# A change to a kernel

A Trainium2 kernel in raw Bass. Each change is traced through the code before it is run; then its result is given, and at the end why.

## The inputs

From the reference program:

~~~python
D_MODEL = 1024
BATCH = 1
SEQ = 256
DEPTH = 2
GRID_W = 64
CTX_LEN = 256
N_HEADS = 8
N_KV_HEADS = 2
HEAD_DIM = 128
Q_PER_KV = N_HEADS // N_KV_HEADS
ROPE_THETA = 10000.0
Q_BLOCK = 128
GLA_HEADS = 4
GLA_DK = D_MODEL // 2 // GLA_HEADS
GLA_DV = D_MODEL // GLA_HEADS
GLA_RANK = 16
GLA_TAU = 16.0
GLA_CHUNK = 64
CONV_CH = D_MODEL
CONV_WIDTH = 31
D_FF = -(-8 * D_MODEL // (3 * 256)) * 256
ALPHA = (2.0 * DEPTH) ** 0.25
BETA = (8.0 * DEPTH) ** -0.25
NORM_EPS = 1e-6
ATT_Q = N_HEADS * HEAD_DIM
ATT_KV = N_KV_HEADS * HEAD_DIM
GLA_K = GLA_HEADS * GLA_DK
GLA_V = GLA_HEADS * GLA_DV
N_BRANCH = 3
MEM_SPLITS = (ATT_KV, ATT_KV, GLA_K, GLA_V, 2 * GLA_RANK)
REST_SPLITS = (ATT_Q, GLA_K, GLA_V, 2 * CONV_CH, N_BRANCH * D_MODEL)
MEM_COLS = sum(MEM_SPLITS)
IN_COLS = MEM_COLS + sum(REST_SPLITS)
D_MIX = D_MODEL
N_MIXERS = 4
D_GROUP = D_MIX // N_MIXERS
MLA_HEADS = 4
MLA_Q_RANK = D_MODEL // 4
MLA_KV_RANK = D_MODEL // 8
MLA_NOPE = 64
MLA_ROPE = 32
CONV_WIDTH_2 = 3
def setup_inputs(seed=0):
    out = dict(first_inputs(seed))
    for name, value in second_inputs(seed + 1).items():
        if name != "x":
            out[name + "_2"] = value
    return out
def setup_inputs(seed=0):
    import zlib
    import numpy as np
    out = dict(_drawn_inputs(seed))
    spreads = {}
    factors = {'ctx': 4.276,
     'c_ctx': 3.286,
     'b_ada': 3.908,
     'q_norm': 38.585,
     'k_norm': 40.969,
     'gla_w_a2': 8.0,
     'gla_b_a': 5.518,
     'gla_norm': 58.639,
     'conv_b_dw': 8.0,
     'conv_ln_g': 35.425,
     'conv_ln_b': 30.262,
     'mla_q_norm_2': 3.652}
    for name, (base, spread) in spreads.items():
        noise = np.random.default_rng([zlib.crc32(name.encode()), seed]).standard_normal(out[name].shape)
        drawn = base * np.exp(spread * noise) if base else spread * noise
        out[name] = jnp.asarray(drawn.astype(out[name].dtype))
    for name, factor in factors.items():
        out[name] = (out[name] * factor).astype(out[name].dtype)
    return out
~~~

## The kernel

This version passes the check below. Parts that the changes do not touch are left out, as marked.

~~~python
import concourse.bass as bass
import numpy as np
from concourse import mybir
from concourse.alu_op_type import AluOpType as ALU
from contextlib import ExitStack
P = 128
D = 1024
KC = D // P
S = 256
QT = S // P
CTX, LAT = 0, 1
DEPTH = 2
EPS = 1e-6
ALPHA = (2.0 * DEPTH) ** 0.25
HEADS, KVH, DH = 8, 2, 128
GH, GDK, GDV, RANK, TAU = 4, 128, 256, 16, 16.0
TAPS = 31
PAD = TAPS // 2
FF = 2816
FC = FF // P
HALF = FC // 2
# ... lines 22 to 30 left out
TILES = 8
SLOTS = 3
ADA_COLS = 256
ADA_CHUNKS = ADA_COLS // P
ADA_GROUPS = 6 * D // ADA_COLS
ADA_LOADS = KC * ADA_CHUNKS // TILES
# ... lines 37 to 43 stand in the diff
                  ("conv_w", 8 * TAPS)):
    VEC1[_name] = sum(n for _, n in VEC1.values()), _n
N_VEC1 = sum(n for _, n in VEC1.values())
# ... lines 47 to 61 left out
GLR = 32 + RANK
# ... lines 63 to 67 left out
    def up(self, name, k=1):
        self.of[name] = self.of.get(name, 0) + k
        return self.of[name]
    def at(self, name):
        return self.of.get(name, 0)
def spread(units, steps):
    return [[u for k, u in enumerate(units) if k * steps // len(units) == j] for j in range(steps)]
def attention_fill(l, s):
    units = [("qg", c) for c in range(GH)] + [("glr", 0)] + [("vg", c) for c in range(GH)]
# ... lines 77 to 79 left out
def gla_fill(l, s):
    units = [("cy", c) for c in range(KC)]
    if s == LAT:
        units += [("r", c) for c in range(KC)]
    if l == 0:
        groups = [(0, g) for g in range(16, ADA_GROUPS)] + [(1, g) for g in range(4)] if s == CTX else [(1, g) for g in range(14, ADA_GROUPS)]
        units += [("ada", g) for g in groups]
# ... lines 87 to 94 stand in the diff
    U8 = mybir.dt.uint8
    ACT = mybir.ActivationFunctionType
    AXX = mybir.AxisListType.X
    with ExitStack() as ctx:
# ... lines 99 to 106 left out
        h_hi = sb("h_hi", [P, KC, S], F32R)
        h_lo = sb("h_lo", [P, KC, S], F32R)
# ... lines 109 to 141 left out
        Q = view(arena1, 0, HEADS, S)
        K = view(arena1, 2048, KVH, 2 * S)
        V = view(arena1, 3072, 2 * QT, KVH * DH)
        state = view(arena1, 4096, 2, GH, GDV)
        KG = view(arena1, 6144, GH, S)
# ... lines 147 to 149 left out
        CV = view(arena2, KC * (S + 2 * PAD), KC, S)
        W = CV
# ... lines 152 to 154 left out
        glr = view(arena2, pt_at + 8 * S, S)
        assert pt_at + 9 * S <= 8192
        Z = view(arena2, 0, 2 * GH, S)
        DL = view(arena2, 0, 2, GH, S)
        B = view(arena2, 2048, 2 * GH, S)
        A = view(arena2, 4096, GH, QT, S)
# ... lines 161 to 163 left out
        osq = view(arena2, 0, KC, S)
        hsq = view(arena1, 7168, KVH + HEADS, S)
# ... lines 166 to 200 left out
        aux = [ctx.enter_context(nc.psum_tensor(f"aux{i}", [P, 512], F32)) for i in range(4)]
# ... lines 202 to 220 left out
        sems = {name: sem(name) for name in NAMES}
        block = ctx.enter_context(nc.Block())
        class Place:
            def __init__(self):
                self.n = Tally()
# ... lines 226 to 231 stand in the diff
                    return base
                return self.turn * PER_HALF[name] + base
            def up(self, name, k=1):
                return self.value(name, self.n.up(name, k))
            def now(self, name):
                return self.value(name, self.n.at(name))
# ... lines 238 to 245 left out
            def leave(self):
                self.turn = None
                for name, k in PER_HALF.items():
                    if self.n.at(name) != self.start.get(name, 0):
                        assert self.n.at(name) - self.start.get(name, 0) == k, (name, self.n.at(name) - self.start.get(name, 0), k)
# ... lines 251 to 256 stand in the diff
            sp.dma_start(cvec[:, :, :], cvec_in).then_inc(sems["c_landed"], 16)
# ... lines 258 to 266 left out
            with sp.Fori(1, LOADS // SLOTS) as i:
                for s in range(SLOTS):
                    sp.wait_ge(sems["lo_ready"], i * SLOTS + (s + 1 - SLOTS))
# ... lines 270 to 275 left out
        def _(pool):
# ... lines 277 to 282 left out
        def _(pe):
            at = Place()
            n = at.n
            def weight(tiles=1):
                t = at.tile
                at.tile += tiles
                load, k = divmod(t, TILES)
                if k == 0:
                    pe.wait_ge(sems["lo_ready"], at.value("lo_ready", load + 1))
                cols = slice(k * P, (k + tiles) * P)
                return w_hi[:, load % SLOTS, cols], w_lo[:, load % SLOTS, cols], k == 0 and load > 0
            def used(mm, first):
                if first:
                    mm.then_inc(sems["w_used"], 1)
            def bank():
                c = n.up("lin_done")
                if c > 4:
                    pe.wait_ge(sems["lin_evac"], at.value("lin_evac", c - 4))
                return at.next_bank()
            def done(mm):
                mm.then_inc(sems["lin_done"], 1)
            def dense(hi, lo, ready=None, kcs=KC):
                o = bank()[:, 0:S]
                for k in range(kcs):
                    whi, wlo, first = weight()
                    if ready:
                        pe.wait_ge(sems[ready[0]], at.value(ready[0], ready[1] + k + 1))
                    used(pe.matmul(o, whi, hi[:, k, :], start=k == 0, stop=False), first)
# ... lines 311 to 316 stand in the diff
                    whi, wlo, first = weight(2)
                    for tt, o in enumerate(banks):
                        xhi, xlo = h_hi[:, k, tt * P:(tt + 1) * P], h_lo[:, k, tt * P:(tt + 1) * P]
# ... lines 320 to 326 left out
            def ada(group):
                o = bank()
                for k in range(KC):
                    whi, wlo, first = weight(ADA_CHUNKS)
# ... lines 331 to 336 left out
                pe.wait_ge(sems["lin_evac"], at.value("lin_evac", rows_moved))
                for c in range(ADA_CHUNKS):
                    mm = pe.matmul(o[:, 2 * c:2 * c + 2], mod_rows[:, b, c * P:(c + 1) * P], c1("pair")[0:4, :], start=True, stop=True)
# ... lines 340 to 346 stand in the diff
                elif kind == "vg":
                    token_major()
                elif kind == "glr":
                    o = bank()
                    for k in range(KC):
                        a = (l * KC + k) * GLR
                        pe.matmul(o[0:GLR, 0:S], wglr_hi[:, a:a + GLR], h_hi[:, k, :], start=k == 0, stop=False)
                        pe.matmul(o[0:GLR, 0:S], wglr_hi[:, a:a + GLR], h_lo[:, k, :], start=False, stop=False)
                        mm = pe.matmul(o[0:GLR, 0:S], wglr_lo[:, a:a + GLR], h_hi[:, k, :], start=False, stop=k == KC - 1)
                    done(mm)
                else:
                    ada(c)
# ... lines 359 to 437 left out
            def feed_forward(x):
                h0 = n.at("h_ready") - KC
                with pe.Fori(0, 2) as i:
# ... lines 441 to 448 stand in the diff
                        dense(s_hi, s_lo, ("s_ready", s0) if c == 0 else None, kcs=HALF)
                    n.up("r_ready", KC)
                    at.leave()
                for c in range(KC if x is not None else 0):
# ... lines 453 to 459 stand in the diff
                        d, h = divmod(2 * j + k, GH)
# ... lines 461 to 469 stand in the diff
                            unit(l, s, u)
                        pair = [aux[2 * (j % 2)], aux[2 * (j % 2) + 1]]
                        if j < STEPS - 1:
                            pe.wait_ge(sems["lev_ready"], at.up("lev_ready"))
                        if j >= 2:
                            pe.wait_ge(sems["a_copied"], at.value("a_copied", a0 + j - 1))
# ... lines 476 to 502 left out
                    pe.wait_ge(sems["lin_evac"], at.value("lin_evac", n.at("lin_done")))
# ... lines 504 to 526 left out
            for l in range(DEPTH):
                for s in (CTX, LAT):
                    full = l == 0 or s == LAT
                    x = X[:, :, s * S:(s + 1) * S]
                    ready = "h_ready", n.at("h_ready")
                    layernorm(x)
                    if l == 0 and s == CTX:
                        pe.wait_ge(sems["c_ready"], at.up("c_ready", 2))
                        for g in range(ADA_FIRST):
                            ada((0, g))
# ... lines 537 to 554 stand in the diff
                    for j in range(len(heads)):
                        if j >= 2:
                            pe.wait_ge(sems["qk_normed"], at.value("qk_normed", q0 + j - 1))
                        spread_row(aux[1 + j % 2][:, 0:S], heads[j][1]).then_inc(sems["spread_done"], 1)
                        if s == LAT and j >= 1:
                            rotate(heads, j - 1, q0, r0)
                    if s == LAT:
                        rotate(heads, len(heads) - 1, q0, r0)
                        n.up("qk_ready", len(heads))
                        pe.wait_ge(sems["qk_ready"], at.value("qk_ready", n.at("qk_ready")))
                    n.up("qk_normed", len(heads))
                    pe.wait_ge(sems["qk_normed"], at.value("qk_normed", n.at("qk_normed")))
                    if full:
# ... lines 568 to 580 left out
                        for c in range(KC):
                            dense(h_hi, h_lo)
                            dense(s_hi, s_lo)
                            if c == 3:
                                variance(osq)
# ... lines 586 to 594 stand in the diff
                        continue
                    pe.wait_ge(sems["sq_ready"], at.up("sq_ready"))
                    head_rows([("head256", c // 2, osq[:, c, :]) for c in range(KC)])
                    first = KC if s == CTX else 0
# ... lines 599 to 606 left out
                    ready = "s_ready", n.at("s_ready")
# ... lines 608 to 610 left out
                    ready = "h_ready", n.at("h_ready")
# ... lines 612 to 621 left out
            for l in range(DEPTH):
# ... lines 623 to 630 stand in the diff
                    if c == 3:
# ... lines 632 to 661 left out
                pe.wait_ge(sems["lin_evac"], at.value("lin_evac", n.at("lin_done")))
# ... lines 663 to 691 left out
                ready = "s_ready", n.at("s_ready")
# ... lines 693 to 701 left out
        def _(act):
            at = Place()
            n = at.n
            def split_to(load):
                while at.split < load:
                    m = at.split
                    at.split += 1
# ... lines 709 to 726 stand in the diff
            def root(b, rows=P, slot=0):
# ... lines 728 to 735 stand in the diff
                    n.up("sq_ready")
            def high_parts(shift=None):
                for c in range(KC):
                    act.wait_ge(sems["t_ready"], at.up("t_ready"))
                    act.activation(h_hi[:, c, :], W[:, c, :], ACT.Identity if shift else ACT.Copy,
                                                   bias=shift(c) if shift else 0.0).then_inc(sems["hi_part"], 1)
# ... lines 742 to 794 left out
            def attention(items, scale, p_tile, pt_tile, high, fill, run):
                def soft(j):
# ... lines 797 to 803 left out
                    src = aux[j % 2] if scale is not None else w2["scores"][:, j % 2, :]
                    for g in range(groups):
                        ins = act.activation(p_tile[:, j % 2, g * w:(g + 1) * w], src[:, g * w:(g + 1) * w], ACT.Exp,
# ... lines 807 to 814 left out
                def move_output(j):
                    groups, place, _, rows = items[j]
# ... lines 817 to 832 left out
            def ada(l, group):
                b = at.n.of.get("ada", 0) % 2
                at.n.up("ada")
                o = arrived(ADA_CHUNKS * KC)
                moved(act.activation(mod_rows[:, b, :], o[0:4, 0:ADA_COLS], ACT.Copy))
                o = arrived(0)
# ... lines 839 to 851 stand in the diff
                    buffered(c, "m_ready") if c else n.up("m_ready", KC)
                    moved(act.activation(y_buf[:, c % 2, :], o[:, 0:S], ACT.Copy))
                elif kind == "r":
                    moved(act.activation(rbuf[:, c, :], arrived()[:, 0:S], ACT.Copy))
# ... lines 856 to 862 stand in the diff
                    o = arrived(0)
                    for k in range(2):
                        ins = act.activation(Z[:, 2 * j + k, :], o[:, k * S:(k + 1) * S], ACT.Identity,
                                             bias=v1(l, "gla_b_a", 2 * j + k))
                    moved(ins)
# ... lines 868 to 878 stand in the diff
                            act.activation(DL[:, j % 2], DL[:, j % 2], ACT.Exp, scale=1.0 / TAU).then_inc(sems["lev_exp"], 1)
                            n.up("lev_exp")
                        for u in fill[j + 1]:
                            unit(l, u)
                act.wait_ge(sems["hat_diff"], at.up("hat_diff"))
                src = DL if s == CTX else B[:, :, :].rearrange("p (d h) t -> p d h t", d=2)
                act.activation(DL[:, :, :, :], src[:, :, :, :], ACT.Exp, scale=1.0 / TAU).then_inc(sems["hat_exp"], 1)
# ... lines 886 to 895 left out
                if full:
                    act.wait_ge(sems["m_ready"], at.value("m_ready", n.at("m_ready")))
                    for h in range(GH):
                        o = arrived(0)
                        moved(act.activation(Q[:, 2 * h:2 * h + 2, :], o[:, :].rearrange("p (c t) -> p c t", c=2), ACT.Copy))
            act.wait_ge(sems["c_landed"], 16)
# ... lines 902 to 908 stand in the diff
                act.wait_ge(sems["params"], PARAMS)
                act.activation(wglr_hi[:, :], wglr[:, :], ACT.Copy).then_inc(sems["glr_split"], 1)
            for l in range(DEPTH):
                for s in (CTX, LAT):
                    full = l == 0 or s == LAT
                    x = X[:, :, s * S:(s + 1) * S]
                    modulated(l, s, 0, first_modulation if l == 0 and s == CTX else None)
                    if full:
                        n.up("y_ready", KC)
                        for c in range(KC):
                            o = arrived()
                            moved(act.activation(YP[:, c, PAD:PAD + S], o[:, 0:S], ACT.Copy))
# ... lines 921 to 943 stand in the diff
                        else:
                            items = [(1, s_hi[:, h, qt * P:(qt + 1) * P], None, (0, P)) for h in range(HEADS) for qt in range(QT)]
                        attention(items, float(DH) ** -0.5, probs, probsT, True, spread(attention_fill(l, s), len(items)),
# ... lines 947 to 949 left out
                        for c in range(KC):
                            o = arrived()
                            buffered(c, "m_ready")
# ... lines 953 to 960 stand in the diff
                            act.wait_ge(sems["t_ready"], at.up("t_ready"))
                            act.activation(CV[:, c, :], CV[:, c, :], ACT.Silu, bias=v1(l, "conv_ln_b", c)).then_inc(sems["act_step"], 1)
                            n.up("act_step")
                        cv0 = n.at("act_step") - KC
                        for c in range(KC):
                            moved(act.activation(Q[:, c, :], arrived()[:, 0:S], ACT.Sigmoid))
                            act.wait_ge(sems["act_step"], cv0 + c + 1)
# ... lines 968 to 976 stand in the diff
                    act.wait_ge(sems["lin_evac"], n.at("lin_evac"))
                    act.activation(osq[:, :, :], Q[:, :, :], ACT.Square).then_inc(sems["sq_ready"], 1)
# ... lines 979 to 983 left out
                    act.wait_ge(sems["lin_evac"], n.at("lin_evac"))
# ... lines 985 to 1009 left out
            for l in range(DEPTH):
# ... lines 1011 to 1022 left out
                act.wait_ge(sems["lin_evac"], n.at("lin_evac"))
# ... lines 1024 to 1063 left out
                rms()
                high_parts()
# ... lines 1066 to 1071 stand in the diff
            n = at.n
            def step(ins):
                ins.then_inc(sems["dve_step"], 1)
                dve.wait_ge(sems["dve_step"], at.up("dve_step"))
            def over(t, k):
                return t.unsqueeze(1).broadcast_to([t.shape[0], k, t.shape[1]])
            def inverse(b, rows=P, slot=0, name="dve_step"):
                dve.wait_ge(sems["std_ready"], at.up("std_ready"))
# ... lines 1080 to 1088 stand in the diff
                dve.wait_ge(sems["mean_done"], at.up("mean_done"))
                for p in range(0, KC, 2):
                    dve.tensor_tensor(dst[:, p:p + 2, :], src[:, p:p + 2, :], over(aux[0][:, 0:S], 2), ALU.subtract).then_inc(sems["xc_ready"], 1)
                    n.up("xc_ready")
            def scale_chunk(src, g, c):
                dve.scalar_tensor_tensor(W[:, c, :], src[:, c, :], g(c), rstd[:, :], ALU.mult, ALU.mult).then_inc(sems["t_ready"], 1)
                n.up("t_ready")
            def low_part(c, shift):
                dve.wait_ge(sems["hi_part"], at.up("hi_part"))
                hi = h_hi[:, c, :].bitcast(F32)
                if shift:
                    dve.scalar_tensor_tensor(h_lo[:, c, :], W[:, c, :], shift(c), hi, ALU.add, ALU.subtract).then_inc(sems["h_ready"], 1)
                    n.up("h_ready")
                else:
                    dve.tensor_tensor(h_lo[:, c, :], W[:, c, :], hi, ALU.subtract).then_inc(sems["h_ready"], 1)
# ... lines 1104 to 1115 left out
                dve.wait_ge(sems["xc_ready"], at.now("xc_ready"))
# ... lines 1117 to 1120 left out
                dve.wait_ge(sems["xc_ready"], at.now("xc_ready"))
# ... lines 1122 to 1138 left out
                    dve.wait_ge(sems["lin_evac"], at.up("lin_evac"))
# ... lines 1140 to 1146 left out
                        dve.wait_ge(sems["lin_evac"], at.up("lin_evac", 2))
# ... lines 1148 to 1155 left out
            CONV_PIECES, PIECE = KC // 2 * PARTS, (TAPS - 1) // PARTS
# ... lines 1157 to 1175 left out
            def attention(items, scale, p_tile, high, fill, run):
                def top(j):
                    groups, bias, sink, qk_scale, _ = items[j]
                    dve.wait_ge(sems["s_done"], at.up("s_done"))
                    st = small[:, j % 2, :]
                    src = aux[j % 2][:, :]
                    if scale is None:
                        src = w2["scores"][:, j % 2, :]
                        step(dve.scalar_tensor_tensor(src, aux[j % 2][:, :], qk_scale, bias, ALU.mult, ALU.add))
                    step(dve.reduce_max(st[:, 0:groups], src.rearrange("p (g k) -> p g k", g=groups), AXX))
                    if sink is not None:
                        dve.tensor_scalar(st[:, 2:2 + groups], st[:, 0:groups], sink, -1.0, ALU.max, ALU.mult).then_inc(sems["nb_ready"], 1)
                        n.up("nb_ready")
                    else:
                        dve.tensor_scalar(st[:, 2:2 + groups], st[:, 0:groups], -1.0 if scale is None else -scale, None, ALU.mult).then_inc(sems["nb_ready"], 1)
                        n.up("nb_ready")
                def normalise(j):
                    groups, _, sink, _, _ = items[j]
# ... lines 1194 to 1199 left out
                    for g in range(groups):
                        p = p_tile[:, j % 2, g * w:(g + 1) * w]
                        ins = dve.tensor_scalar(p, p, st[:, 6 + g:7 + g], None, ALU.mult)
                    ins.then_inc(sems["pn_ready"], 1)
                    n.up("pn_ready")
                def low(j):
                    groups, _, _, _, (hi, lo) = items[j]
                    dve.wait_ge(sems["o_hi"], at.up("o_hi"))
# ... lines 1208 to 1216 stand in the diff
                        low(j - 2)
# ... lines 1218 to 1222 left out
            def modulation():
                for l, g, chunk in pending:
                    dve.wait_ge(sems["lin_evac"], chunk)
# ... lines 1226 to 1231 left out
            def unit(l, u, y0=None):
                kind, c = u
                if kind == "conv":
                    convolve(l, c, y0)
                elif kind == "cy":
                    dve.wait_ge(sems["lin_evac"], at.up("lin_evac"))
                    merge_chunk(c, Q[:, c, :])
                else:
                    n.up("lin_evac", 2 if kind in ("vg", "ada") else 1)
# ... lines 1241 to 1251 stand in the diff
                            src, dst = src[:, ::-1], dst[:, ::-1]
                        ins = dve.tensor_tensor_scan(dst, src, src, 0.0, ALU.add, ALU.bypass)
                step(ins)
                if full:
# ... lines 1256 to 1276 left out
                    def decay(j):
# ... lines 1278 to 1283 left out
                        dve.tensor_tensor(dr, dr, qr if d == 0 else kr, ALU.mult).then_inc(sems["lev_ready"], 1)
                        n.up("lev_ready")
                    def place(j):
                        pair = [aux[2 * (j % 2)], aux[2 * (j % 2) + 1]]
                        dve.wait_ge(sems["gram_done"], g0 + j + 1)
                        if j < 2:
                            kt, qs = (0, P) if j == 0 else (1, 0)
                            dve.tensor_copy(A[:, :, kt, qs:qs + P], pair[0][:, :].rearrange("p (h q) -> p h q", h=GH)).then_inc(sems["a_copied"], 1)
                            n.up("a_copied")
                            return
                        dve.wait_ge(sems["a_copied"], at.now("a_copied"))
                        for kt in range(QT):
                            ins = dve.copy_predicated(A[:, :, kt, kt * P:(kt + 1) * P], over(masks[:, j - 2, :], GH),
# ... lines 1297 to 1304 stand in the diff
                        if j < STEPS - 1:
# ... lines 1306 to 1316 stand in the diff
                        b = B[:, d * GH:(d + 1) * GH, :]
                        ins = dve.tensor_tensor(DL[:, d], b[:, :, a:a + 1].broadcast_to([P, GH, S]), b, ALU.subtract)
                    ins.then_inc(sems["hat_diff"], 1)
                    n.up("hat_diff")
                else:
                    dve.tensor_copy(small[:, 0, 15:16], B[:, 0, 0:1]).then_inc(sems["hat_diff"], 1)
# ... lines 1323 to 1325 left out
                for d in range(2):
                    ins = dve.tensor_tensor(DL[:, d], DL[:, d], t, ALU.mult)
                ins.then_inc(sems["hat_ready"], 1)
# ... lines 1329 to 1332 left out
            dve.tensor_tensor(c_hl[:, :, 2:4], cvec[:, :, :], c_hl[:, :, 0:2].bitcast(F32), ALU.subtract).then_inc(sems["c_ready"], 1)
            n.up("c_ready")
            def first_modulation():
# ... lines 1336 to 1341 left out
                dve.tensor_tensor(wglr_lo[:, :], wglr[:, :], wglr_hi[:, :].bitcast(F32), ALU.subtract).then_inc(sems["glr_split"], 1)
            for l in range(DEPTH):
                for s in (CTX, LAT):
                    full = l == 0 or s == LAT
                    x = X[:, :, s * S:(s + 1) * S]
                    modulated(l, x, s, 0, 8, first_modulation if l == 0 and s == CTX else None)
                    if full:
# ... lines 1349 to 1351 left out
                        for c in range(KC):
                            dve.wait_ge(sems["lin_evac"], at.up("lin_evac", 2))
                            y = YP[:, c, PAD:PAD + S]
                            dve.tensor_tensor(y, y, gate_buf[:, c % 2, :], ALU.mult).then_inc(sems["y_ready"], 1)
                            n.up("y_ready")
# ... lines 1357 to 1366 stand in the diff
                    base = n.at("qk_normed")
                    def normed(j):
                        t, name = heads[j]
                        dve.wait_ge(sems["spread_done"], at.up("spread_done"))
                        dve.scalar_tensor_tensor(t, t, v1(l, name), aux[1 + j % 2][:, 0:S], ALU.mult, ALU.mult).then_inc(sems["qk_normed"], 1)
                        n.up("qk_normed")
                    def rotated(j):
                        t, _ = heads[j]
# ... lines 1375 to 1378 left out
                        dve.tensor_tensor(t, t, tmp[:, :], ALU.add).then_inc(sems["qk_ready"], 1)
                        n.up("qk_ready")
                        dve.wait_ge(sems["qk_ready"], at.now("qk_ready"))
                    for j in range(len(heads)):
                        normed(j)
                        if s == LAT and j >= 1:
# ... lines 1385 to 1391 stand in the diff
                        else:
                            items = [(1, None, None, None, (s_hi[:, h, qt * P:(qt + 1) * P], s_lo[:, h, qt * P:(qt + 1) * P]))
                                     for h in range(HEADS) for qt in range(QT)]
                        fill = spread(attention_fill(l, s), len(items))
                        pieces = spread([("conv", p) for p in range(piece, CONV_PIECES)], len(items))
                        attention(items, float(DH) ** -0.5, probs, True, [f + p for f, p in zip(fill, pieces)], lambda u: unit(l, u, y0))
                        dve.wait_ge(sems["dve_step"], at.now("dve_step"))
                        dve.tensor_copy(small[:, 0, 15:16], CV[:, 0, 0:1]).then_inc(sems["conv_done"], 1)
                        modulation()
                        centre(CV, CV)
                        for c in range(KC):
                            dve.wait_ge(sems["lin_evac"], at.up("lin_evac", 2))
                            merge_chunk(c, gate_buf[:, c % 2, :], first=True)
                            if c == 3:
                                inverse(aux[1])
                                dve.wait_ge(sems["xc_ready"], at.now("xc_ready"))
                                for k in range(KC):
                                    scale_chunk(CV, lambda k: v1(l, "conv_ln_g", k), k)
                        n.up("lin_evac", KC)
                        for c in range(KC):
# ... lines 1412 to 1419 stand in the diff
                    inverse(aux[0], ROWS, name="row_ready")
# ... lines 1421 to 1434 left out
                    for c in range(KC):
                        dve.wait_ge(sems["lin_evac"], at.up("lin_evac"))
# ... lines 1437 to 1462 left out
                dve.wait_ge(sems["lin_evac"], at.up("lin_evac", 9))
# ... lines 1464 to 1476 left out
                dve.wait_ge(sems["lin_evac"], at.up("lin_evac", 4))
# ... lines 1478 to 1486 left out
                dve.wait_ge(sems["lin_evac"], at.up("lin_evac", 3 + 2 * MH + 2))
# ... lines 1488 to 1547 left out
        k, v, kg, vg, _, q, qg, r, ca, cg, g_att, g_gla, g_conv = np.split(
            w["w_in"], np.cumsum([256, 256, 512, 1024, 32, 1024, 512, 1024, 1024, 1024, 1024, 1024]), axis=1)
        chunks = {"qg": tiles(qg), "cy": tiles(w["w_conv_o"]), "r": tiles(r), "glr": np.zeros((1, 0, P, P), np.float32),
                  "vg": [token_tiles(vg[:, j * 2 * P:(j + 1) * 2 * P]) for j in range(GH)]}
        def unit(kind, c):
            return ada[c[0]][c[1]] if kind == "ada" else chunks[kind][c]
        for s in (CTX, LAT):
            if l == DEPTH - 1 and s == CTX:
                parts += [tiles(k), token_tiles(v), tiles(kg)] + chunks["vg"]
# ... lines 1557 to 1565 left out
    cq, ckv, kr, gb, gc, uc, up, qs, ks, vs = np.split(
        w["w_in"], np.cumsum([256, 128, 32, 256, 256, 256, 256, 256, 128]), axis=1)
# ... lines 1568 to 1634 left out
        glr = np.zeros((D, GLR), np.float32)
# ... lines 1636 to 1678 left out
~~~

## The check

Each version is built for the chip and then run in the instruction-level simulator with its race detector on. The run must end, and the outputs must be finite and agree with the reference within bounds. A version can fail by a data race, a semaphore race, a deadlock, NaN or inf, wrong values, a read of memory that it has not written, or a refusal by the build. The simulator fills memory that was never written with NaN and refuses most reads of bytes that still belong to an earlier tile. The race detector takes semaphore waits and drains, with what follows from them, as order. Queue order serves between TensorE's matmuls and transposes, except in the row-tile case below; on another engine it does not order a compute instruction's write after an earlier compute instruction's read, whatever the distance. It also counts as data races, when nothing orders them, two engines on one PSUM bank and 32-partition quadrant, reads included; two matmuls from different row tiles of one tiling mode into one bank and quadrant; and two Pool instructions in which different Q7 cores both read or both write the same 16 partitions, the cores being counted from each operand's start partition. A wait on an engine's compute instruction covers its earlier compute instructions. Most reads of SBUF or PSUM bytes last written under another tensor's name are refused, padding included.

## Change 1, to the kernel above

~~~diff
--- before.py
+++ after.py
@@ -37,7 +37,7 @@
 ADA_FIRST = 2 * D // ADA_COLS
 PASS_LOADS = 16 + 2 + 8 + 2 + 8 + 4 + 4 + 3 * 16 + 8 + 8 + 3 * FC
 USED = DEPTH * ADA_GROUPS * ADA_LOADS + 3 * PASS_LOADS + (2 + 2 + 8 + 4) + DEPTH * (16 + 8 + 3 * FC)
-LOADS = -(-(USED + 2) // SLOTS) * SLOTS
+LOADS = -(-(USED + SLOTS) // SLOTS) * SLOTS
 VEC1 = {}
 for _name, _n in (("b_ada", 48), ("q_norm", 1), ("k_norm", 1), ("gla_b_a", 8), ("gla_norm", 2), ("conv_b", 8),
                   ("conv_ln_g", 8), ("conv_ln_b", 8), ("ln1_g", 8), ("ln1_b", 8), ("ln2_g", 8), ("ln2_b", 8),
@@ -87,8 +87,10 @@
     return units
 STEPS = 2 * len(LEVELS) + 1
 def gla_steps(l, s):
+    if l == DEPTH - 1 and s == CTX:
+        return [[("kg", 2), ("kg", 3)] + [("vg", c) for c in range(GH)]]
     units = gla_fill(l, s)
-    return [units[:3]] + spread(units[3:], STEPS)
+    return [units[:5]] + spread(units[5:], STEPS)
 def program(nc, stream, xt_in, cvec_in, vec1_in, vec2_in, glr_in, a2_in, const1_in, const2_in, small2_in, mask_in, out):
     F32 = mybir.dt.float32
     F32R = mybir.dt.float32r
@@ -226,6 +228,7 @@
                 self.tile = 0
                 self.bank = 0
                 self.split = 0
+                self.tile_done = 0
                 self.turn = None
             def value(self, name, base):
                 if self.turn is None or not PER_HALF.get(name):
@@ -251,6 +254,7 @@
                         self.n.up(name, k)
                 self.split += self.split - self.first[1]
                 self.tile += self.tile - self.first[0]
+                self.tile_done = self.tile
         PARAMS = 16 * 5
         @block.sync
         def _(sp):
@@ -311,6 +315,19 @@
                     pe.matmul(o, whi, lo[:, k, :], start=False, stop=False)
                     mm = pe.matmul(o, wlo, hi[:, k, :], start=False, stop=k == kcs - 1)
                 done(mm)
+            def dense_together(chunks, ready):
+                banks, start = [bank() for _ in range(chunks)], at.tile
+                for k in range(KC):
+                    pe.wait_ge(sems[ready[0]], at.value(ready[0], ready[1] + k + 1))
+                    for c, o in enumerate(banks):
+                        at.tile = start + c * KC + k
+                        whi, wlo, first = weight()
+                        mm = pe.matmul(o[:, 0:S], whi, h_hi[:, k, :], start=k == 0, stop=False)
+                        used(mm, first if c == 0 else k == KC - 1)
+                        pe.matmul(o[:, 0:S], whi, h_lo[:, k, :], start=False, stop=False)
+                        mm = pe.matmul(o[:, 0:S], wlo, h_hi[:, k, :], start=False, stop=k == KC - 1)
+                        if k == KC - 1:
+                            done(mm)
             def token_major():
                 banks = [bank(), bank()]
                 for k in range(KC):
@@ -340,7 +357,7 @@
                 done(mm)
             def unit(l, s, u):
                 kind, c = u
-                if kind in ("qg", "r"):
+                if kind in ("qg", "kg", "r"):
                     dense(h_hi, h_lo)
                 elif kind == "cy":
                     dense(s_hi, s_lo, ("s_ready", n.at("s_ready") - KC))
@@ -441,8 +458,9 @@
                     at.enter(i)
                     pe.wait_ge(sems["lin_evac"], at.value("lin_evac", n.at("lin_done")))
                     at.bank = 0
-                    for c in range(2 * HALF):
-                        dense(h_hi, h_lo, ("h_ready", h0) if c == 0 else None)
+                    dense_together(2, ("h_ready", h0))
+                    for c in range(2, 2 * HALF):
+                        dense(h_hi, h_lo)
                     s0 = n.at("s_ready")
                     n.up("s_ready", HALF)
                     for c in range(KC):
@@ -453,7 +471,7 @@
                     pe.wait_ge(sems["r_ready"], n.at("r_ready") - KC + c + 1)
                     mean_chunk(x, c)
             def gla(l, s, full):
-                fill = gla_steps(l, s) if full else None
+                fill = gla_steps(l, s)
                 for j in range(4):
                     o = bank()
                     for k in range(2):
@@ -461,9 +479,9 @@
                         mm = pe.matmul(o[:, k * S:(k + 1) * S], wa2[32 * d:32 * d + RANK, l, h * GDK:(h + 1) * GDK],
                                        glr[32 * d:32 * d + RANK, :], start=True, stop=True)
                     done(mm)
+                for u in fill[0]:
+                    unit(l, s, u)
                 if full:
-                    for u in fill[0]:
-                        unit(l, s, u)
                     a0 = n.at("a_copied")
                     for j in range(STEPS):
                         for u in fill[j + 1]:
@@ -537,18 +555,20 @@
                         pe.wait_ge(sems["glr_split"], at.up("glr_split", 2))
                     n.up("h_ready", KC)
                     if full:
-                        for c in range(2 * KC):
-                            dense(h_hi, h_lo, ready if c == 0 else None)
-                    for c in range(KVH):
-                        dense(h_hi, h_lo, ready if c == 0 else None)
-                    if full:
-                        for c in range(HEADS):
+                        dense_together(2, ready)
+                        for c in range(2, 2 * KC):
                             dense(h_hi, h_lo)
+                        for c in range(KVH + HEADS):
+                            dense(h_hi, h_lo)
+                    else:
+                        dense_together(KVH, ready)
                     token_major()
+                    if not full:
+                        unit(l, s, ("glr", 0))
                     heads = [(K[:, c, s * S:(s + 1) * S], c) for c in range(KVH)] + [(Q[:, c, :], KVH + c) for c in range(HEADS) if full]
                     pe.wait_ge(sems["sq_ready"], at.up("sq_ready"))
                     head_rows([("head128", c, hsq[:, c, :]) for _, c in heads])
-                    for c in range(GH):
+                    for c in range(GH if full else 2):
                         dense(h_hi, h_lo)
                     pe.wait_ge(sems["row_ready"], at.up("row_ready"))
                     q0, r0 = n.at("qk_normed"), n.at("qk_ready")
@@ -586,9 +606,6 @@
                         for c in range(KC):
                             dense(h_hi, h_lo)
                         n.up("s_ready", KC)
-                    else:
-                        for u in [("glr", 0)] + [("vg", c) for c in range(GH)]:
-                            unit(l, s, u)
                     pe.wait_ge(sems["lin_evac"], at.value("lin_evac", n.at("lin_done")))
                     gla(l, s, full)
                     if not full:
@@ -623,8 +640,8 @@
                 variance(M)
                 ready = "h_ready", n.at("h_ready")
                 n.up("h_ready", KC)
-                for c in range(3):
-                    dense(h_hi, h_lo, ready if c == 0 else None)
+                dense_together(2, ready)
+                dense(h_hi, h_lo)
                 dense(h_hi, h_lo)
                 for c in range(12):
                     dense(h_hi, h_lo)
@@ -709,18 +726,20 @@
                     slot, turn = m % SLOTS, m // SLOTS
                     add = 16 * (turn + 1)
                     act.wait_ge(landed[slot], add if at.turn is None else at.turn * (16 * HALF) + add)
-                    if m >= SLOTS:
+                    if m - SLOTS >= at.tile_done // TILES:
                         act.wait_ge(sems["w_used"], at.value("w_used", m - SLOTS + 1))
                     act.activation(w_hi[:, slot, :], w_raw[:, slot, :], ACT.Copy).then_inc(sems["hi_ready"], 1)
             def arrived(tiles=KC):
                 at.tile += tiles
                 if tiles:
-                    split_to((at.tile - 1) // TILES + 3)
+                    split_to((at.tile - 1) // TILES + SLOTS)
                 act.wait_ge(sems["lin_done"], at.up("lin_done"))
+                at.tile_done = at.tile
                 n.up("lin_evac")
                 return at.next_bank()
             def moved(ins):
                 ins.then_inc(sems["lin_evac"], 1)
+                split_to(at.tile // TILES + SLOTS)
             def step(ins):
                 ins.then_inc(sems["act_step"], 1)
                 act.wait_ge(sems["act_step"], n.up("act_step"))
@@ -728,8 +747,8 @@
                 act.wait_ge(sems["var_done"], at.up("var_done"))
                 act.activation(std[0:rows, slot, :], b[0:rows, 0:S], ACT.Sqrt, bias=EPS).then_inc(sems["std_ready"], 1)
                 n.up("std_ready")
-            def squares(src, dst, ready=None):
-                for p in range(0, KC, 2):
+            def squares(src, dst, ready=None, pieces=range(0, KC, 2)):
+                for p in pieces:
                     if ready:
                         act.wait_ge(sems[ready], at.up(ready))
                     act.activation(dst[:, p:p + 2, :], src[:, p:p + 2, :], ACT.Square).then_inc(sems["sq_ready"], 1)
@@ -839,13 +858,15 @@
                 moved(act.activation(mod[:, l, ADA_CHUNKS * group:ADA_CHUNKS * (group + 1), :], o[:, 0:2 * ADA_CHUNKS].rearrange("p (c s) -> p c s", s=2), ACT.Copy))
             def unit(l, u):
                 kind, c = u
-                if kind == "qg":
+                if kind == "kg":
+                    moved(act.activation(KG[:, c, :], arrived()[:, 0:S], ACT.Copy))
+                elif kind == "qg":
                     moved(act.activation(QG[:, c, :], arrived()[:, 0:S], ACT.Copy, scale=float(GDK) ** -0.5))
                 elif kind == "glr":
                     moved(act.activation(glr[0:GLR, :], arrived(0)[0:GLR, 0:S], ACT.Copy))
                 elif kind == "vg":
                     for tt in range(QT):
-                        o = arrived(0 if tt else 2 * KC)
+                        o = arrived()
                         moved(act.activation(VG[:, tt, 2 * P * c:2 * P * (c + 1)], o[:, 0:2 * P], ACT.Copy))
                 elif kind == "cy":
                     o = arrived()
@@ -856,7 +877,7 @@
                 else:
                     ada(*c)
             def gla(l, s, full):
-                fill = gla_steps(l, s) if full else None
+                fill = gla_steps(l, s)
                 if full:
                     act.wait_ge(sems["s_ready"], at.value("s_ready", n.at("s_ready")))
                 for j in range(4):
@@ -868,11 +889,12 @@
                 act.wait_ge(sems["lin_evac"], n.at("lin_evac"))
                 step(act.activation(B[:, :, :], Z[:, :, :], ACT.Abs))
                 step(act.activation(B[:, :, :], B[:, :, :], ACT.Exp, scale=-1.0))
-                act.activation(B[:, :, :], B[:, :, :], ACT.Ln, bias=1.0).then_inc(sems["ln_ready"], 1)
-                n.up("ln_ready")
+                for d in range(2):
+                    act.activation(B[:, d * GH:(d + 1) * GH, :], B[:, d * GH:(d + 1) * GH, :], ACT.Ln, bias=1.0).then_inc(sems["ln_ready"], 1)
+                n.up("ln_ready", 2)
+                for u in fill[0]:
+                    unit(l, u)
                 if full:
-                    for u in fill[0]:
-                        unit(l, u)
                     for j in range(STEPS):
                         if j < STEPS - 1:
                             act.wait_ge(sems["diff_ready"], at.up("diff_ready"))
@@ -902,7 +924,7 @@
             step(act.activation(cvec[:, :, :], cvec[:, :, :], ACT.Silu))
             act.activation(c_hl[:, :, 0:2], cvec[:, :, :], ACT.Copy).then_inc(sems["c_ready"], 1)
             n.up("c_ready")
-            split_to(2)
+            split_to(SLOTS)
             def first_modulation():
                 for g in range(ADA_FIRST):
                     ada(0, g)
@@ -921,23 +943,21 @@
                             o = arrived()
                             buffered(c, "y_ready")
                             moved(act.activation(gate_buf[:, c % 2, :], o[:, 0:S], ACT.Sigmoid))
-                    for c in range(KVH):
-                        moved(act.activation(K[:, c, s * S:(s + 1) * S], arrived()[:, 0:S], ACT.Copy))
-                    if full:
-                        for c in range(HEADS):
-                            moved(act.activation(Q[:, c, :], arrived()[:, 0:S], ACT.Copy))
-                    for tt in range(QT):
-                        o = arrived(0 if tt else 2 * KC)
-                        moved(act.activation(V[:, s * QT + tt, :], o[:, 0:KVH * DH], ACT.Copy))
-                    act.wait_ge(sems["lin_evac"], n.at("lin_evac"))
-                    ins = act.activation(hsq[:, 0:KVH, :], K[:, :, s * S:(s + 1) * S], ACT.Square)
-                    if full:
-                        ins = act.activation(hsq[:, KVH:, :], Q[:, :, :], ACT.Square)
+                    heads = [K[:, c, s * S:(s + 1) * S] for c in range(KVH)] + [Q[:, c, :] for c in range(HEADS) if full]
+                    for c, t in enumerate(heads):
+                        moved(act.activation(t, arrived()[:, 0:S], ACT.Copy))
+                        act.wait_ge(sems["lin_evac"], at.now("lin_evac"))
+                        ins = act.activation(hsq[:, c, :], t, ACT.Square)
                     ins.then_inc(sems["sq_ready"], 1)
                     n.up("sq_ready")
+                    for tt in range(QT):
+                        o = arrived()
+                        moved(act.activation(V[:, s * QT + tt, :], o[:, 0:KVH * DH], ACT.Copy))
+                    if not full:
+                        unit(l, ("glr", 0))
                     root(aux[0], ROWS)
-                    for c in range(GH):
-                        moved(act.activation(KG[:, c, :], arrived()[:, 0:S], ACT.Copy))
+                    for c in range(GH if full else 2):
+                        unit(l, ("kg", c))
                     if full:
                         if s == CTX:
                             items = [(QT, s_hi[:, h, :], None, (0, P)) for h in range(HEADS)]
@@ -953,8 +973,8 @@
                             moved(act.activation(gate_buf[:, c % 2, :], o[:, 0:S], ACT.Sigmoid))
                             o = arrived()
                             moved(act.activation(y_buf[:, c % 2, :], o[:, 0:S], ACT.Copy))
-                            if c == 0:
-                                squares(CV, osq, "xc_ready")
+                            if c < 2:
+                                squares(CV, osq, "xc_ready", range(4 * c, 4 * c + 4, 2))
                             if c == 3:
                                 root(aux[1])
                         for c in range(KC):
@@ -968,9 +988,6 @@
                             act.activation(s_hi[:, c, :], CV[:, c, :], ACT.Copy).then_inc(sems["cv32_ready"], 1)
                             n.up("cv32_ready")
                         n.up("s_ready", KC)
-                    else:
-                        for u in [("glr", 0)] + [("vg", c) for c in range(GH)]:
-                            unit(l, u)
                     gla(l, s, full)
                     if not full:
                         continue
@@ -1066,6 +1083,8 @@
                 feed_forward(None)
                 act.wait_ge(sems["r_ready"], n.at("r_ready"))
             rms()
+            at.tile_done = LOADS * TILES
+            split_to(LOADS)
         @block.vector
         def _(dve):
             at = Place()
@@ -1080,9 +1099,8 @@
                 r, t, v = rstd[0:rows, :], tmp[0:rows, :], b[0:rows, 0:S]
                 step(dve.reciprocal(r, std[0:rows, slot, :]))
                 step(dve.scalar_tensor_tensor(t, v, EPS, r, ALU.add, ALU.mult))
-                step(dve.tensor_tensor(t, t, r, ALU.mult))
-                step(dve.tensor_scalar(t, t, -0.5, 1.5, ALU.mult, ALU.add))
-                dve.tensor_tensor(r, r, t, ALU.mult).then_inc(sems[name], 1)
+                step(dve.scalar_tensor_tensor(t, t, -0.5, r, ALU.mult, ALU.mult))
+                dve.scalar_tensor_tensor(r, t, 1.5, r, ALU.add, ALU.mult).then_inc(sems[name], 1)
                 n.up(name)
                 dve.wait_ge(sems[name], at.now(name))
             def centre(src, dst):
@@ -1208,9 +1226,9 @@
                     dve.tensor_tensor(lo, aux[3][:, 0:groups * P], hi.bitcast(F32), ALU.subtract).then_inc(sems["o_ready"], 1)
                     n.up("o_ready")
                 for j in range(len(items)):
+                    top(j)
                     if j >= 1:
                         normalise(j - 1)
-                    top(j)
                     for u in fill[j]:
                         run(u)
                     if high and j >= 2:
@@ -1241,11 +1259,12 @@
                     if kind == "ada":
                         pending.append((c[0], c[1], n.at("lin_evac")))
             def gla(l, s, full):
-                fill = gla_steps(l, s) if full else None
+                fill = gla_steps(l, s)
                 dve.wait_ge(sems["lin_evac"], at.up("lin_evac", 4))
-                dve.wait_ge(sems["ln_ready"], at.up("ln_ready"))
-                step(dve.scalar_tensor_tensor(Z[:, :, :], Z[:, :, :], 0.0, B[:, :, :], ALU.min, ALU.subtract))
                 for d in range(2):
+                    dve.wait_ge(sems["ln_ready"], at.up("ln_ready"))
+                    zd = Z[:, d * GH:(d + 1) * GH, :]
+                    step(dve.scalar_tensor_tensor(zd, zd, 0.0, B[:, d * GH:(d + 1) * GH, :], ALU.min, ALU.subtract))
                     for h in range(GH):
                         src, dst = Z[:, d * GH + h, :], B[:, d * GH + h, :]
                         if d == 1:
@@ -1297,8 +1316,6 @@
                                                       pair[kt][:, :].rearrange("p (h q) -> p h q", h=GH))
                         ins.then_inc(sems["a_copied"], 1)
                         n.up("a_copied")
-                    for u in fill[0]:
-                        unit(l, u)
                     for j in range(STEPS):
                         if j >= 1:
                             decay(j - 1)
@@ -1306,11 +1323,16 @@
                             differences(j)
                         if j >= 2:
                             place(j - 2)
-                        for u in fill[j + 1]:
+                        for u in fill[j]:
                             unit(l, u)
+                    for u in fill[STEPS]:
+                        unit(l, u)
                     place(STEPS - 2)
                     place(STEPS - 1)
                     n.up("gram_done", STEPS)
+                else:
+                    for u in fill[0]:
+                        unit(l, u)
                 if s == CTX:
                     for d in range(2):
                         a = S - 1 if d == 0 else 0
@@ -1357,10 +1379,10 @@
                             for _ in range(1 + c % 2 if c else 0):
                                 convolve(l, piece, y0)
                                 piece += 1
-                        for _ in range(6):
+                        for _ in range(3):
                             convolve(l, piece, y0)
                             piece += 1
-                    n.up("lin_evac", KVH + (HEADS if full else 0) + QT)
+                    n.up("lin_evac", KVH + QT + (HEADS if full else 1))
                     inverse(aux[0], ROWS, name="row_ready")
                     heads = [(K[:, c, s * S:(s + 1) * S], "k_norm") for c in range(KVH)]
                     heads += [(Q[:, c, :], "q_norm") for c in range(HEADS) if full]
@@ -1385,7 +1407,7 @@
                             rotated(j - 1)
                     if s == LAT:
                         rotated(len(heads) - 1)
-                    n.up("lin_evac", GH)
+                    n.up("lin_evac", GH if full else 2)
                     if full:
                         if s == CTX:
                             items = [(QT, None, None, None, (s_hi[:, h, :], s_lo[:, h, :])) for h in range(HEADS)]
@@ -1412,8 +1434,6 @@
                             dve.wait_ge(sems["cv32_ready"], at.up("cv32_ready"))
                             dve.tensor_tensor(s_lo[:, c, :], CV[:, c, :], s_hi[:, c, :].bitcast(F32), ALU.subtract).then_inc(sems["s_ready"], 1)
                             n.up("s_ready")
-                    else:
-                        n.up("lin_evac", 1 + 2 * GH)
                     gla(l, s, full)
                     if not full:
                         continue
~~~

### Trace

1. Hunks in order.
- `LOADS` is rounded from `USED + SLOTS`.
- `gla_steps` gains a list for layer 1 CTX, and its first list grows from 3 units to 5.
- `Place.tile_done` is added, and `leave` sets it.
- `dense_together` runs two chunks k-interleaved over two PSUM banks and two loads.
- PE `unit` accepts "kg". The feed-forward, first projections and second-part projections use `dense_together`.
- PE `gla` always runs `fill[0]`. In the non-full pass `glr` moves ahead of the head rows, and kg 2, 3 and vg move into `gla`.
- ACT: `split_to` may skip `w_used`; `arrived` and `moved` split further ahead; `squares` takes pieces; `hsq` is written per head before V; Ln is in two halves; a final `split_to(LOADS)` is added.
- DVE: a shorter `inverse`, `top(j)` before `normalise(j-1)`, Z by halves, fill one step later, three early convolve pieces instead of six, new `lin_evac` counts.

2. Load count. PASS_LOADS = 16+2+8+2+8+4+4+48+8+8+66 = 174. USED = 96 + 522 + 16 + 180 = 814. Old LOADS was 816; the new one is ceil(817/3)*3 = 819. After the last used load 813, `moved` splits to 814+3 = 817, and the tail splits 817 and 818. Those waits are skipped because `tile_done = LOADS * TILES`; slots 814 and 815 hold padding no matmul reads. Pool's read of the old `w_hi` is ordered: load 817's DMA waits `lo_ready` 815. Stream padding is left out.

3. Can `split_to` overwrite a slot still in use? Take a dense chunk on load L. `arrived` sets at.tile = 8(L+1) and splits up to m = L+2; with `tile_done//8` = L, m-3 = L-1 is skipped, since the chunk ending load L-1 was already awaited through `lin_done`. After the wait, `tile_done` = 8(L+1) and `moved` splits m = L+3; m-3 = L, finished by that `lin_done`. For ada, 16 tiles give m = L+3 before the wait: m-3 = L is not below L, so `w_used` ≥ L+1 is awaited, which PE gives on entering load L+1. Token-major: the first half claims only 8 tiles, while its `done` comes after load L in either case. Chunks of 11 tiles: `T//8 - 1` is always below `T//8`. Pool's `w_lo` write follows `hi_ready`, hence the same ACT wait.

4. `dense_together`, start 8L. k=0, c=0 waits `lo_ready` L+1 and increments `w_used` on its first matmul, meaning load L-1 is finished. k=0, c=1 waits `lo_ready` L+2 without an increment. At k=7 c=1's first matmul increments: load L's last matmuls precede it, as MATMULs complete in program order in the Trainium skill's TensorE page. at.tile ends at 8L+16. Alignment: ada and token-major use 16 tiles, a dense chunk 8, a feed-forward half 22*8 + 8*11 = 264 = 33 loads. Both loads are split before PE needs them, because ACT holds three. The banks differ, and each `bank()` waits for its evacuation.

5. Loop consistency. The split lead must be equal at entry and exit of each half. `moved` leaves at.tile//8 + 3 whenever at.tile is a multiple of 8, true at both ends. The ACT feed-forward body is left out; the printed helpers give a lead of 3 at each `moved`.

6. `sq_ready` now precedes the V copies. Does PE still learn that V has landed? ACT's `root(aux[0], ROWS)` follows V; its `std_ready` releases `inverse`, whose `row_ready` PE awaits before attention. That chain covers V. Each square waits `at.now("lin_evac")`, so K and Q are complete before being squared.

7. Layer 1 CTX counts. ACT order: K 2, V 2, glr 1, kg 2, Z 4, kg 2, vg 8 = 21. DVE: 2+2+1, then 2, then 4, then 1+1+8 = 21. PE order is K, V, glr, head rows, kg 0–1, Z, kg 2–3, vg; the stream is k, v, kg, vg, and glr uses no stream tiles. PE's `lin_evac` wait before `gla` still covers glr.

8. In that pass KG 2–3 and VG are evacuated after Z, and DVE adds counts without waiting. The hat product must follow `hat_exp`, since it consumes DL written by ACT's Exp; that Exp stands after `fill[0]` on ACT, so it covers KG and VG. PE's state matmuls depend on `hat_ready`, which carries the same order. The exact wait line is left out.

9. Ln halves. `ln_ready` 1 covers Abs and both earlier Exps, so DVE may overwrite Z half 0. Its scans write B 0–3 while ACT writes B 4–7: disjoint. The second half waits `ln_ready` 2, and `step` stands between each subtraction and its scans.

10. Fill shift in full `gla`: can it cycle? ACT's `fill[0]` holds cy 0–4; cy 2 needs DVE's merge of cy 0. DVE reaches it after `differences(0)`, which needs only B as far as printed. In general, DVE step j needs `lev_exp(j-1)`, behind ACT's fill up to j-1, whose merges DVE did by step j-1. `place(j-2)` needs gram j-2, behind PE fill j-1, likewise merged. At the end `fill[STEPS]` runs before `place(STEPS - 1)`. DVE order matches ACT order, so `lin_evac` values agree.

11. Attention swap. `top(j)` uses `small[:, j % 2]`, `normalise(j-1)` the other half. Reuse of a slot by `top(j)` follows `normalise(j-2)`, done in iteration j-1. The danger is PE issuing scores j only after transposing j-1, which would deadlock with `top(j)` ahead of `normalise(j-1)`. Those PE lines are left out; `aux[j % 2]` and `probs[:, j % 2]` show two items in flight.

12. `inverse`: ((t·-0.5)·r + 1.5)·r equals the old Newton step; only the unchanged line reads PSUM. `squares` pieces 0, 2 then 4, 6 give four `sq_ready` before ACT's root at c = 3. The convolve list starts at the running `piece`, so the three deferred pieces still run before `conv_done`.

13. No printed line yields a fault. The riskiest new access is the early overwrite of `w_hi` without `w_used`, closed by the `lin_done` wait preceding `at.tile_done = at.tile`; the main residual doubt is the unseen PE order in attention. The forecast is a pass.

Verdict before the run: it passes the check (chance of passing: 82 in 100).

### Result

The version passed the check.

## Why change 1 passed

A near version deadlocked:

~~~text
DeadlockException: Deadlock detected!
simulate(): machine quiescent with 7 timeline(s) still parked — deadlock:
  The program has branches, so an instruction said to be still to come may never run.
  Core 0: ACT is stuck at I-24198 (Activation, kernel.py:730): w_used (Sem105) is 813 and must be >= 815. Everything found on this core that adds to it has run; PE I-19166 (Matmult, kernel.py:314) is the last in program order.
  Core 0: SP is stuck at I-31346 (EventSemaphore, just after kernel.py:277): barrier_Pool_Activation_PE_DVE_SP_release (Sem97) is 0 and must be >= 1. PL I-31349 (EventSemaphore) would add 4, but comes 8 instructions after I-117, where PL is stuck.
[cut]
~~~

From that version to this one:

~~~diff
--- before.py
+++ after.py
@@ -459,6 +459,6 @@
                     pe.wait_ge(sems["lin_evac"], at.value("lin_evac", n.at("lin_done")))
                     at.bank = 0
-                    dense_together(3, ("h_ready", h0))
-                    for c in range(3, 2 * HALF):
+                    dense_together(2, ("h_ready", h0))
+                    for c in range(2, 2 * HALF):
                         dense(h_hi, h_lo)
                     s0 = n.at("s_ready")
@@ -556,6 +556,6 @@
                     n.up("h_ready", KC)
                     if full:
-                        dense_together(3, ready)
-                        for c in range(3, 2 * KC):
+                        dense_together(2, ready)
+                        for c in range(2, 2 * KC):
                             dense(h_hi, h_lo)
                         for c in range(KVH + HEADS):
@@ -641,5 +641,6 @@
                 ready = "h_ready", n.at("h_ready")
                 n.up("h_ready", KC)
-                dense_together(3, ready)
+                dense_together(2, ready)
+                dense(h_hi, h_lo)
                 dense(h_hi, h_lo)
                 for c in range(12):
@@ -1083,4 +1084,5 @@
                 act.wait_ge(sems["r_ready"], n.at("r_ready"))
             rms()
+            at.tile_done = LOADS * TILES
             split_to(LOADS)
         @block.vector
~~~

The easiest place to break is the tail of ACT's stream. `used` increments `w_used` once per entered load except load 0. USED is 814 (loads 0 to 813), so `w_used` ends at 813. LOADS rounds to 819, and all 819 must be split.

After the last used chunk, `moved` splits through load 816; its test, 813 >= 814, is false, so no wait is issued. `split_to(LOADS)` then reaches load 817. Without the extra line the test `m - SLOTS >= at.tile_done // TILES` is 814 >= 814, and ACT waits for `w_used` >= 817 - 3 + 1 = 815. That matches the message: ACT stuck at 813, needing 815, with every increment already run. `at.tile_done = LOADS * TILES` makes the tests 814 >= 819 and 815 >= 819, both false. Skipping is sound: the overwritten loads 814 and 815 are read by no matmul.

The near version also had `dense_together(3, ...)`. Reaching all 813 increments shows that the three-chunk form did not stop that run; by itself with the tail line it is not run.

Earlier skips are safe because `arrived` sets `tile_done` only after its `lin_done` wait. The deciding rule, that a wait above a semaphore's final count never ends, follows from the code and the message.

On a chip. No chip run of this version is shown, and a pass in the simulator leaves that open.

The trace in hindsight. The forecast was right. Step 2 decided it: it names the tail loads 817 and 818 and the line that skips their waits. Step 1's "`arrived` and `moved` split further ahead" is false for `arrived`: `SLOTS` is 3, so `(at.tile - 1) // TILES + SLOTS` is the old bound, and only `moved` gained a split. Step 9 is false in "both earlier Exps": `gla` issues one Abs and one Exp before Ln. Step 2's "slots 814 and 815" are loads, in slots 1 and 2. Step 3's "`T//8 - 1` is always below `T//8`" holds for `moved` only; in `arrived` an 11-tile chunk starting at tile 0 reaches m = 3, tests 0 >= 0 and does wait. Token-major completion in step 3, ACT's feed-forward body in step 5, the hat wait in step 8 and PE's attention order in step 11 rested on left-out lines; the pass settles the attention doubt for the simulator.

To carry over. When a producer is run ahead past the last consumed item of a padded stream, compute the consumer semaphore's final count and check each tail wait against it, or find the line that skips those waits.
